# A change to a kernel

A Trainium2 kernel in Tile for eight cores. Each change is traced through the code before it is run; then its result is given, and at the end why.

## The inputs

From the reference program:

~~~python
D_MODEL = 1024
BATCH = 1
SEQ = 2048
DEPTH = 1
HEAD_DIM = 64
MIX_WIDTH = D_MODEL
N_MIXERS = 4
HEADS_PER_MIXER = MIX_WIDTH // (N_MIXERS * HEAD_DIM)
GROUP_WIDTH = HEADS_PER_MIXER * HEAD_DIM
N_HEADS_TOTAL = N_MIXERS * HEADS_PER_MIXER
QUERY_BLOCK = 128
NUM_BUCKETS = 32
REL_MAX_DIST = 2048
DILATED_CONFIGS = ((128, 1), (512, 4), (2048, 16))
SWA_WINDOW = 128
SWA_KV_HEADS = HEADS_PER_MIXER // 2
DIFF_QK_DIM = HEAD_DIM // 2
CMP_LEN = 32
CMP_STRIDE = 16
CMP_HIDDEN = 256
SLC_BLOCK = 64
SLC_TOPK = 16
NSA_WINDOW = 512
NSA_BRANCHES = 3
RMS_EPS = 1e-6
NEG_INF = -1e30
FORCE_SELECT = 1e9
TINY = 1e-30
PROJ_SIZES = (
    GROUP_WIDTH, GROUP_WIDTH, GROUP_WIDTH,
    GROUP_WIDTH, SWA_KV_HEADS * HEAD_DIM, SWA_KV_HEADS * HEAD_DIM,
    GROUP_WIDTH, GROUP_WIDTH, GROUP_WIDTH,
    GROUP_WIDTH, HEAD_DIM, HEAD_DIM, HEAD_DIM, HEAD_DIM, HEAD_DIM, HEAD_DIM,
    HEADS_PER_MIXER * NSA_BRANCHES,
    MIX_WIDTH,
)
PROJ_WIDTH = sum(PROJ_SIZES)
def setup_float32(seed: int = 0) -> dict:
    key = jax.random.key(0)
    ks = jax.random.split(key, 15)
    nrm = lambda k, shape, sc: sc * jax.random.normal(k, shape, jnp.float32)
    return {
        'x': nrm(ks[0], (BATCH, SEQ, D_MODEL), 1.0),
        'rel_bias_table': nrm(ks[1], (NUM_BUCKETS, N_HEADS_TOTAL), 0.5),
        'norm_w': 1.0 + nrm(ks[2], (DEPTH, D_MODEL), 0.02),
        'w_in': nrm(ks[3], (DEPTH, D_MODEL, PROJ_WIDTH), D_MODEL ** -0.5),
        'w_out': nrm(ks[4], (DEPTH, MIX_WIDTH, D_MODEL), MIX_WIDTH ** -0.5),
        'qk_gain': 1.0 + nrm(ks[5], (DEPTH, 8, HEAD_DIM), 0.02),
        'qk_gain_diff': 1.0 + nrm(ks[6], (DEPTH, 2, DIFF_QK_DIM), 0.02),
        'attn_sinks': nrm(ks[7], (DEPTH, HEADS_PER_MIXER), 1.0),
        'diff_lambda': nrm(ks[8], (DEPTH, 4, DIFF_QK_DIM), 0.1),
        'diff_subln': 1.0 + nrm(ks[9], (DEPTH, HEAD_DIM), 0.02),
        'cmp_pos': nrm(ks[10], (DEPTH, 2, CMP_LEN, HEAD_DIM), 0.02),
        'cmp_w1': nrm(ks[11], (DEPTH, 2, CMP_LEN * HEAD_DIM, CMP_HIDDEN), (CMP_LEN * HEAD_DIM) ** -0.5),
        'cmp_b1': nrm(ks[12], (DEPTH, 2, CMP_HIDDEN), 0.02),
        'cmp_w2': nrm(ks[13], (DEPTH, 2, CMP_HIDDEN, HEAD_DIM), CMP_HIDDEN ** -0.5),
        'cmp_b2': nrm(ks[14], (DEPTH, 2, HEAD_DIM), 0.02),
    }
def setup_float32(seed=0):
    import zlib
    import numpy as np
    out = dict(_drawn_inputs(seed))
    spreads = {}
    factors = {'norm_w': 5.385,
     'qk_gain': 8.0,
     'qk_gain_diff': 8.0,
     'attn_sinks': 8.0,
     'diff_lambda': 4.771,
     'diff_subln': 8.0,
     'cmp_pos': 8.0,
     'cmp_b1': 8.0,
     'cmp_b2': 8.0}
    for name, (base, spread) in spreads.items():
        noise = np.random.default_rng([zlib.crc32(name.encode()), seed]).standard_normal(out[name].shape)
        drawn = base * np.exp(spread * noise) if base else spread * noise
        out[name] = __import__('jax').numpy.asarray(drawn.astype(out[name].dtype))
    for name, factor in factors.items():
        out[name] = (out[name] * factor).astype(out[name].dtype)
    return out
def setup_inputs():
    return {k: jnp.asarray(v).astype(jnp.bfloat16) for k, v in setup_float32(0).items()}
~~~

## The kernel

This version passes the check below. Parts that the changes do not touch are left out, as marked.

~~~python
import math
import ml_dtypes
import numpy as np
import concourse.bass as bass
from concourse import mybir
F32 = mybir.dt.float32
BF = mybir.dt.bfloat16
FH = mybir.dt.float16
OP = mybir.AluOpType
AF = mybir.ActivationFunctionType
AX = mybir.AxisListType
RG = [list(range(8))]
NEG = -1e30
EPS = 1e-6
DBG = {}
def input_shard_spec():
    return {}
def _bucket(d):
    n = np.maximum(d, 0)
    nf = np.maximum(n, 1).astype(np.float32)
    large = 16 + (np.log(nf / np.float32(16)) / np.float32(math.log(128.0)) * np.float32(16)).astype(np.int32)
    large = np.minimum(large, 31)
    return np.where(n < 16, n, large)
def _onehot_main():
    z = np.arange(1152)
    d = np.concatenate([2 * (1023 - z), 2 * (1023 - z) + 1])
    oh = np.zeros((38, 2304), np.float32)
    oh[_bucket(d), np.arange(2304)] = 1.0
    oh[32] = np.where(d < 0, NEG, 0)
    oh[33] = np.where(d > 127, NEG, 0)
    oh[34] = np.where(d > 511, NEG, 0)
    w = (d <= 128).astype(int) + ((d % 4 == 0) & (d <= 512)) + ((d % 16 == 0) & (d <= 2048))
    oh[35] = np.where((w == 0) & (d >= 0), NEG, 0)
    lw = np.log(np.maximum(w, 1)).astype(np.float32)
    hi = lw.astype(ml_dtypes.bfloat16).astype(np.float32)
    oh[36] = hi
    oh[37] = lw - hi
    return oh.astype(ml_dtypes.bfloat16)
def _onehot_cmp():
    oh = np.zeros((33, 16, 256), np.float32)
    for rr in range(16):
        k = 125 - np.arange(256)
        d = 16 * k + (16 - rr)
        oh[_bucket(d), rr, np.arange(256)] = 1.0
        oh[32, rr] = np.where(d < 0, NEG, 0)
    return oh.reshape(33, 4096).astype(ml_dtypes.bfloat16)
def _perms():
    I = np.eye(128)
    pk = np.zeros((128, 128))
    ps = np.zeros((128, 128))
# ... lines 51 to 60 left out
def kernel(tc, ins, outs):
    nc = tc.nc
    x, w_in, w_out = ins["x"], ins["w_in"], ins["w_out"]
    out = outs[0]
    pid = nc.partition_id()
    hd = pid // 2
    par = pid % 2
    V, S, G, T, SY = nc.vector, nc.scalar, nc.gpsimd, nc.tensor, nc.sync
    def dbg(name, ap, dtype):
        if name in DBG:
            t = nc.dram_tensor(name, [int(s) for s in ap.shape], dtype)
            SY.dma_start(out=t[tuple(slice(None) for _ in ap.shape)], in_=ap)
    c_oh = nc.inline_tensor(_onehot_main(), name="c_oh")
    c_ohc = nc.inline_tensor(_onehot_cmp(), name="c_ohc")
# ... lines 75 to 82 left out
    eb[np.arange(1024) // 32, np.arange(1024)] = 1
    c_e = nc.inline_tensor(eb.astype(ml_dtypes.bfloat16), name="c_e")
    u = np.arange(64) - 32
    strip = np.zeros((128, 2, 64), np.float32)
# ... lines 87 to 92 left out
    tie = np.stack([1 + (32 - jj) * 2.0**-21, (33 - jj) * 1e-36]).astype(np.float32)
    c_tie = nc.inline_tensor(tie, name="c_tie")
    sel2 = np.zeros((128, 2))
    sel2[33, 0] = 1
    sel2[32, 1] = 1
    c_sel2 = nc.inline_tensor(sel2.astype(ml_dtypes.bfloat16), name="c_sel2")
    vd32 = nc.dram_tensor("vd32", [2304], F32)
    vdb = nc.dram_tensor("vdb", [5, 2304], BF)
    vdc = nc.dram_tensor("vdc", [4, 4096], BF)
    from contextlib import ExitStack
    es = ExitStack()
    cp = es.enter_context(tc.sbuf_pool(name="const", bufs=1))
    ap_ = es.enter_context(tc.sbuf_pool(name="arena", bufs=1))
    pbig = es.enter_context(tc.psum_pool(name="pbig", bufs=2))
    ppt = es.enter_context(tc.psum_pool(name="ppt", bufs=2))
    psm = es.enter_context(tc.psum_pool(name="psm", bufs=2))
    def big():
        return pbig.tile([128, 1024], F32, name="big")
    def ptt():
        return ppt.tile([128, 1024], FH, name="ptt")
    def sml():
        return psm.tile([128, 512], F32, name="sml")
    K = 1024
    R0 = 0
    R1 = R0 + 40 * K
    R2 = R1 + 16 * K
    R3 = R2 + 13 * K
    R4 = R3 + 16 * K
    R5 = R4 + 16 * K
    R6 = R5 + 13 * K
    R7 = R6 + 8 * K + 128
    class Reg:
        def __init__(self, base):
            self.o = base
        def __call__(self, name, shape, dtype, bufs=1):
            n = int(np.prod(shape[1:])) * (4 if dtype == F32 else 2)
            n = (n + 31) // 32 * 32
            t = ap_.tile(shape, dtype, name=name, bufs=bufs, offset=self.o)
            self.o += n * bufs
            return t
    class Ring:
        def __init__(self, reg, name, shape, dtype, bufs):
            self.a = (name, shape, dtype, bufs, reg.o)
            n = int(np.prod(shape[1:])) * (4 if dtype == F32 else 2)
            reg.o += (n + 31) // 32 * 32 * bufs
        def __call__(self):
            name, shape, dtype, bufs, o = self.a
            return ap_.tile(shape, dtype, name=name, bufs=bufs, offset=o)
    perm = cp.tile([128, 6, 128], FH, name="perm")
    permb = cp.tile([128, 128], BF, name="permb")
    RCV = cp.tile([128, 16, 512], FH, name="RCV")
    RCVD = cp.tile([128, 16, 256], FH, name="RCVD")
    RM = cp.tile([128, 16, 64], BF, name="RM")
    BA = cp.tile([128, 768], F32, name="BA")
    BAn = cp.tile([128, 4, 2, 64], F32, name="BAn")
    BB = cp.tile([128, 3, 2, 64], BF, name="BB")
    BC = cp.tile([128, 16, 2, 64], BF, name="BC")
    BD = cp.tile([128, 16, 2, 64], BF, name="BD")
    BW = cp.tile([128, 6, 2, 64], BF, name="BW")
    E = cp.tile([128, 1024], BF, name="E")
    sg = cp.tile([128, 4, 2, 2, 128], FH, name="sg")
    OCT = cp.tile([128, 2, 4, 128], FH, name="OCT")
    sel2t = cp.tile([128, 2], BF, name="sel2t")
    lam = cp.tile([128, 1], F32, name="lam")
    sinkc = cp.tile([128, 1], F32, name="sinkc")
    nsink = cp.tile([128, 1], F32, name="nsink")
    gC = cp.tile([128, 1], F32, name="gC")
    gm = cp.tile([128, 6], F32, name="gm")
    CF = cp.tile([128, 8, 2], F32, name="CF")
    epst = cp.tile([128, 1], F32, name="epst")
    mhalf = cp.tile([128, 1], F32, name="mhalf")
    Id = perm[:, 0, :]
    Pk = perm[:, 1, :]
    Pks = perm[:, 2, :]
    Rev = perm[:, 3, :]
    Pc = perm[:, 4, :]
    r7 = Reg(R7)
    r7x = Reg(R7)
    xt = []
    for hf in range(2):
        t = r7x(f"xt{hf}", [128, 1024], BF)
        SY.dma_start(out=t[:], in_=x[0, bass.ds(pid * 128 + hf * 1024, 128), :])
        xt.append(t)
    r7.o = r7x.o
    S.dma_start(out=perm[:], in_=c_perm[:, :].rearrange("p (a b) -> p a b", a=6))
    xT = r7("xT", [128, 8, 256], FH)
    SD = [Reg(R7 + 1280 * i)(f"SD{i}", [128, 10, 64], FH) for i in range(2)]
    wv = w_in[0].rearrange("(k d) c -> d k c", d=128)
    WT = {}
    def loadw(reg, c0, c1):
        t = reg(f"W{c0}", [128, 8, c1 - c0], BF)
        SY.dma_start(out=t[:], in_=wv[:, :, c0:c1])
        WT[c0] = t
    r0 = Reg(R0)
    loadw(Reg(R4), 2048, 2700)
    loadw(r0, 1280, 2048)
    loadw(r0, 0, 768)
    loadw(r0, 768, 1280)
    V.memset(epst[:], EPS)
    V.memset(mhalf[:], -0.5)
    nw = cp.tile([128, 8], BF, name="nw")
    S.dma_start(out=nw[:], in_=ins["norm_w"][0, :].rearrange("(k d) -> d k", d=128), allow_slow_non_contiguous=True)
    r1 = Reg(R1)
    oh = r1("oh", [38, 2304], BF)
    vbb = r1("vbb", [5, 2304], BF)
    r2 = Reg(r1.o)
    ohc = r2("ohc", [33, 4096], BF)
    vb32 = r2("vb32", [1, 2304], F32)
    vcb = Reg(R1)("vcb", [4, 4096], BF)
    tab = cp.tile([38, 9], BF, name="tab")
    S.dma_start(out=oh[:], in_=c_oh[:, :])
    S.dma_start(out=tab[32:38, :], in_=c_ext[:, :])
    rbt = ins["rel_bias_table"]
    SY.dma_start(out=tab[0:32, 0:4], in_=bass.AP(tensor=rbt[:, :].tensor, offset=hd, ap=[[16, 32], [4, 4]]), allow_slow_non_contiguous=True)
    S.dma_start(out=tab[0:32, 5:9], in_=rbt[:, 12:16], allow_slow_non_contiguous=True)
    S.dma_start(out=ohc[:], in_=c_ohc[:, :])
    V.tensor_copy(out=tab[0:32, 4:5], in_=tab[0:32, 3:4])
    qg = ins["qk_gain"]
    g11 = cp.tile([11, 128], BF, name="g11")
    S.dma_start(out=g11[0:8, :].rearrange("a (b c) -> a b c", b=2), in_=bass.AP(tensor=qg[0].tensor, offset=0, ap=[[64, 8], [0, 2], [1, 64]]))
    S.dma_start(out=g11[8:10, :].rearrange("a (b c) -> a b c", b=4), in_=bass.AP(tensor=ins["qk_gain_diff"][0].tensor, offset=0, ap=[[32, 2], [0, 4], [1, 32]]))
    S.dma_start(out=g11[10:11, :].rearrange("a (b c) -> a b c", b=2), in_=bass.AP(tensor=ins["diff_subln"][:, :].tensor, offset=0, ap=[[64, 1], [0, 2], [1, 64]]))
    posr = cp.tile([32, 2, 64], BF, name="posr")
    S.dma_start(out=posr[:], in_=ins["cmp_pos"][0].rearrange("k l d -> l k d"))
    dl = cp.tile([128, 4, 32], BF, name="dl")
    S.dma_start(out=dl[:], in_=ins["diff_lambda"][0].rearrange("a b -> (a b)").partition_broadcast(128).rearrange("p (a b) -> p a b", a=4))
    sk_b = cp.tile([128, 1], BF, name="sk_b")
    SY.dma_start(out=sk_b[:], in_=ins["attn_sinks"][0, bass.ds(hd, 1)].partition_broadcast(128), allow_slow_non_contiguous=True)
    S.dma_start(out=sel2t[:], in_=c_sel2[:, :])
    G.memset(E[:], 0.0)
    S.dma_start(out=E[0:32, :], in_=c_e[:, :])
    tiet = cp.tile([128, 2, 32], F32, name="tiet")
    S.dma_start(out=tiet[:], in_=c_tie[:, :].rearrange("a b -> (a b)").partition_broadcast(128).rearrange("p (a b) -> p a b", a=2))
    b1 = r7("b1", [128, 512], BF)
    S.dma_start(out=b1[:], in_=ins["cmp_b1"][0].rearrange("a b -> (a b)").partition_broadcast(128))
    b2 = r7("b2", [128, 128], BF)
    S.dma_start(out=b2[:], in_=ins["cmp_b2"][0].rearrange("a b -> (a b)").partition_broadcast(128))
    osq = r7.o
    sqr = Ring(r7, "sq", [128, 640], F32, 2)
    small = es.enter_context(tc.sbuf_pool(name="small", bufs=2))
    def rstd(dst, ss, inv):
        S.activation(dst, ss, AF.Ln, bias=epst[:], scale=inv)
        S.activation(dst, dst, AF.Exp, scale=-0.5)
    nwf = cp.tile([128, 8], F32, name="nwf")
    V.tensor_copy(out=nwf[:], in_=nw[:])
    for hf in range(2):
        junk = big()
        ss = small.tile([128, 1], F32, name="xss")
        S.activation(junk[:], xt[hf][:], AF.Square, accum_out=ss[:])
        rs = small.tile([128, 1], F32, name="xrs")
        rstd(rs[:], ss[:], 1.0 / 1024)
        dg = small.tile([128, 128], FH, name="dg")
        V.tensor_scalar_mul(dg[:], Id, rs[:])
        pt = big()
        for k in range(8):
            T.matmul(pt[:, k * 128 : (k + 1) * 128], lhsT=xt[hf][:, k * 128 : (k + 1) * 128], rhs=dg[:], start=True, stop=True)
        V.tensor_tensor(
            out=xT[:, :, hf * 128 : (hf + 1) * 128],
            in0=pt[:].rearrange("p (k t) -> p k t", k=8),
            in1=nwf[:].unsqueeze(2).broadcast_to([128, 8, 128]),
            op=OP.mult,
        )
    dbg("d_xT", xT[:], FH)
    gps = sml()
    T.matmul(gps[:, 0:11], lhsT=g11[:], rhs=perm[0:11, 0, 0:11], start=True, stop=True)
    T.matmul(gps[:, 64:96], lhsT=posr[:].rearrange("p a b -> p (a b)"), rhs=perm[0:32, 0, 0:32], start=True, stop=True)
    gains = cp.tile([128, 11], F32, name="gains")
    posT = cp.tile([128, 2, 16], F32, name="posT")
    V.tensor_copy(out=gains[:], in_=gps[:, 0:11])
    V.tensor_copy(out=posT[:].rearrange("p a b -> p (a b)"), in_=gps[:, 64:96])
    G.tensor_tensor(out=gm[:, 0:2], in0=gains[:, 0:4:2], in1=gains[:, 1:4:2], op=OP.mult)
    G.tensor_tensor(out=gm[:, 2:5], in0=gains[:, 5:8], in1=gains[:, 4:5].broadcast_to([128, 3]), op=OP.mult)
    G.tensor_tensor(out=gm[:, 5:6], in0=gains[:, 8:9], in1=gains[:, 9:10], op=OP.mult)
    G.tensor_scalar_mul(gm[:, 0:5], gm[:, 0:5], 0.125)
    G.tensor_scalar_mul(gm[:, 5:6], gm[:, 5:6], 32.0**-0.5)
    G.memset(gC[:], 1.0)
    G.tensor_scalar_mul(gC[0:64, :], gains[0:64, 10:11], 1.0 - (0.8 - 0.6 * math.exp(0.0)))
    dlp = cp.tile([128, 2, 32], F32, name="dlp")
    V.tensor_tensor(out=dlp[:], in0=dl[:, 0::2, :], in1=dl[:, 1::2, :], op=OP.mult)
    dls = cp.tile([128, 2], F32, name="dls")
    V.tensor_reduce(out=dls[:], in_=dlp[:], axis=AX.X, op=OP.add)
    dle = cp.tile([128, 2], F32, name="dle")
    S.activation(dle[:], dls[:], AF.Exp)
    G.tensor_tensor(out=lam[:], in0=dle[:, 1:2], in1=dle[:, 0:1], op=OP.subtract)
    G.tensor_scalar(out=lam[:], in0=lam[:], scalar1=1.0, scalar2=-(0.8 - 0.6 * math.exp(0.0)), op0=OP.mult, op1=OP.add)
    G.tensor_copy(out=sinkc[:], in_=sk_b[:])
    G.tensor_scalar_mul(nsink[:], sk_b[:], -1.0)
    for a in range(3):
        ps = big()
        n = min(1024, 2304 - a * 1024)
        for b in range(0, n, 512):
            nn = min(512, n - b)
            T.matmul(ps[0:5, b : b + nn], lhsT=tab[:, 0:5], rhs=oh[:, a * 1024 + b : a * 1024 + b + nn], start=True, stop=True)
        S.copy(out=vbb[:, a * 1024 : a * 1024 + n], in_=ps[0:5, 0:n])
        V.tensor_copy(out=vb32[:, a * 1024 : a * 1024 + n], in_=ps[0:1, 0:n])
    SY.dma_start(out=vd32[:].unsqueeze(0), in_=vb32[:])
    SY.dma_start(out=vdb[:, :], in_=vbb[:])
    for a in range(4):
        ps = big()
        for b in range(2):
            T.matmul(ps[0:4, b * 512 : b * 512 + 512], lhsT=tab[0:33, 5:9], rhs=ohc[:, a * 1024 + b * 512 : a * 1024 + b * 512 + 512], start=True, stop=True)
        S.copy(out=vcb[:, a * 1024 : (a + 1) * 1024], in_=ps[0:4, :])
    SY.dma_start(out=vdc[:, :], in_=vcb[:])
    vdt, vbt, vct = vd32[:].tensor, vdb[:, :].tensor, vdc[:, :].tensor
    def toep(t, off, n):
        return bass.AP(tensor=t, offset=off, ap=[[1, 128], [1, n]])
    oth = 1152 + (1 - par)
    r2 = Reg(R2)
    BCt = r2("BCt", [128, 2, 1024], BF)
    BDt = r2("BDt", [128, 2, 1024], BF)
    BWt = r2("BWt", [128, 2, 384], BF)
    BBt = r2("BBt", [128, 2, 192], BF)
    evn = par * 1152
    odd = (1 - par) * 1153
    SY.dma_start(out=BA[:], in_=toep(vdt, 0, 768))
    gv = lambda ap: ap.rearrange("p (g j) -> p g j", j=64)
    SY.dma_start(out=BAn[:, :, 0, :], in_=bass.AP(tensor=vdt, offset=768, ap=[[1, 128], [64, 4], [1, 64]]))
    SY.dma_start(out=BAn[:, :, 1, :], in_=bass.AP(tensor=vdt, offset=oth + 768, ap=[[1, 128], [64, 4], [1, 64]]))
    SY.dma_start(out=BBt[:, 0, :], in_=toep(vbt, 2304 + 832, 192))
    SY.dma_start(out=BBt[:, 1, :], in_=toep(vbt, oth + (2304 + 832), 192))
    for t, row, lo, n in ((BCt, 2, 0, 1024), (BWt, 4, 640, 384), (BDt, 3, 0, 1024)):
        SY.dma_start(out=t[:, 0, :], in_=toep(vbt, evn + row * 2304 + lo, n))
        SY.dma_start(out=t[:, 1, :], in_=toep(vbt, odd + row * 2304 + lo, n))
    for t, tt in ((BB, BBt), (BC, BCt), (BW, BWt), (BD, BDt)):
        V.tensor_copy(out=t[:].rearrange("p g o j -> p o g j"), in_=tt[:].rearrange("p o (g j) -> p o g j", j=64))
    r5 = Reg(R5)
    ST = [r5(f"ST{hf}", [128, 4, 10, 64], FH) for hf in range(2)]
    gat = cp.tile([128, 2, 12], FH, name="gat")
    def proj(hf, c0, c1):
        ps = big()
        for b in range(c0, c1, 512):
            nn = min(512, c1 - b)
            for k in range(8):
                T.matmul(ps[:, b - c0 : b - c0 + nn], lhsT=xT[:, k, hf * 128 : (hf + 1) * 128], rhs=WT[c0][:, k, b - c0 : b - c0 + nn], start=(k == 0), stop=(k == 7))
        return ps
    def rms(src, nb, w):
        sq = sqr()
        sv = sq[:, 0 : nb * w]
        S.activation(sv, src, AF.Square)
        ss = small.tile([128, 16], F32, name="ss")
        V.tensor_reduce(out=ss[:, 0:nb], in_=sv.rearrange("p (n w) -> p n w", w=w), axis=AX.X, op=OP.add)
        rs = small.tile([128, 16], F32, name="rs")
        rstd(rs[:, 0:nb], ss[:, 0:nb], 1.0 / w)
        return rs
    osk = r7.o
    SKN = r7("SKN", [128, 2, 2, 128], FH)
    SKD = r7("SKD", [128, 2, 256], FH)
    qn = r7("qn", [128, 2, 2, 128], FH)
    RKV = Reg(R6)("RKV", [128, 4112], FH)
    G.memset(RKV[:, 4096:4112], 0.0)
    for hf in range(2):
        ps = proj(hf, 2048, 2700)
        st, sd = ST[hf], SD[hf]
        rs = rms(ps[:, 0:640], 10, 64)
        S.copy(out=sd[:, 4:6, :], in_=ps[:, 256:384].rearrange("p (h d) -> p h d", h=2))
        kvv = ps[:, 384:640].rearrange("p (a k d) -> p a k d", a=2, k=2)
        S.copy(out=sd[:, 8:10, :], in_=kvv[:, :, 1, :])
        V.tensor_tensor(out=sd[:, 6:8, :], in0=kvv[:, :, 0, :], in1=rs[:, 6:10:2].unsqueeze(2).broadcast_to([128, 2, 64]), op=OP.mult)
        V.tensor_tensor(out=sd[:, 0:4, :], in0=ps[:, 0:256].rearrange("p (h d) -> p h d", h=4), in1=rs[:, 0:4].unsqueeze(2).broadcast_to([128, 4, 64]), op=OP.mult)
        G.tensor_copy(out=st[:, :, 5, :], in_=sd[:, 0:4, :])
        th = small.tile([128, 12], F32, name="th")
# ... lines 354 to 359 left out
        pt = ptt()
        T.transpose(pt[:, 0:128], sdf[:, 256:384], Id)
        T.transpose(pt[:, 128:256], sdf[:, 384:512], Pk)
        for a in range(2):
            T.transpose(pt[:, 256 + a * 128 : 384 + a * 128], sdf[:, a * 128 : a * 128 + 128], Rev)
        pv = sml()
        T.matmul(pv[:, 0:128], lhsT=Pk, rhs=sdf[:, 512:640], start=True, stop=True)
        for uu in range(2):
            V.tensor_tensor(
                out=SKN[:, uu, hf, :].rearrange("p (e l) -> p e l", l=16),
                in0=pt[:, 0:128].rearrange("p (e l) -> p e l", l=16),
                in1=posT[:, uu, :].unsqueeze(1).broadcast_to([128, 8, 16]),
                op=OP.add,
            )
        S.copy(out=SKD[:, hf, 0:128], in_=pt[:, 128:256])
        S.copy(out=SKD[:, hf, 128:256], in_=pv[:, 0:128])
        V.tensor_scalar_mul(qn[:, hf, :, :], pt[:, 256:512].rearrange("p (a t) -> p a t", a=2), gm[:, 2:3])
    RK4 = RKV[:, 0:4096].rearrange("p (t r c) -> p t r c", t=4, r=8)
# ... lines 378 to 384 left out
    SND = Reg(R1)("SND", [128, 8, 2, 512], FH)
    for hf in range(2):
        st = ST[hf]
        ps = proj(hf, 1280, 2048)
        rs = rms(ps[:, 0:512], 16, 32)
        for a, slot in ((0, 4), (1, 2)):
            V.tensor_tensor(
                out=st[:, :, slot, :].rearrange("p h (c d) -> p h c d", c=2),
                in0=ps[:, a * 256 : a * 256 + 256].rearrange("p (h c d) -> p h c d", h=4, c=2),
                in1=rs[:, a * 8 : a * 8 + 8].rearrange("p (h c) -> p h c", c=2).unsqueeze(3).broadcast_to([128, 4, 2, 32]),
                op=OP.mult,
            )
        S.copy(out=st[:, :, 9, :], in_=ps[:, 512:768].rearrange("p (h d) -> p h d", h=4))
        ps = proj(hf, 0, 768)
        qk = ps[:, 0:512].rearrange("p (n d) -> p n d", n=8)
        rs = rms(ps[:, 0:512], 8, 64)
        V.tensor_tensor(
            out=st[:, :, 3::-3, :].rearrange("p h a d -> p a h d"),
            in0=ps[:, 0:512].rearrange("p (a h d) -> p a h d", a=2, h=4),
            in1=rs[:, 0:8].rearrange("p (a h) -> p a h", a=2).unsqueeze(3).broadcast_to([128, 2, 4, 64]),
            op=OP.mult,
        )
        S.copy(out=st[:, :, 7, :], in_=ps[:, 512:768].rearrange("p (h d) -> p h d", h=4))
        ps = proj(hf, 768, 1280)
        qk = ps[:, 0:384].rearrange("p (n d) -> p n d", n=6)
        rs = rms(ps[:, 0:384], 6, 64)
        V.tensor_tensor(out=st[:, :, 6, :], in0=qk[:, 0:4, :], in1=rs[:, 0:4].unsqueeze(2).broadcast_to([128, 4, 64]), op=OP.mult)
        for a in range(2):
            V.tensor_tensor(out=st[:, a::2, 1, :], in0=qk[:, 4:6, :], in1=rs[:, 4:6].unsqueeze(2).broadcast_to([128, 2, 64]), op=OP.mult)
        for a in range(2):
            S.copy(out=st[:, a::2, 8, :], in_=ps[:, 384:512].rearrange("p (h d) -> p h d", h=2))
        sf = [st[:, h].rearrange("p a b -> p (a b)") for h in range(4)]
        sn = SND[:, :, hf, :]
        p1 = ptt()
        for h in range(4):
            for p, pp in ((0, Pk), (1, Pks)):
                T.transpose(p1[:, (2 * h + p) * 128 : (2 * h + p + 1) * 128], sf[h][:, 0:128], pp)
        S.copy(out=sn[:, :, 0:128], in_=p1[:].rearrange("p (s c) -> p s c", s=8))
        p2 = ptt()
        for h in range(4):
            T.transpose(p2[:, h * 128 : h * 128 + 128], sf[h][:, 128:256], Pk)
        for h in range(4):
            T.transpose(p2[:, 512 + h * 128 : 640 + h * 128], sf[h][:, 256:384], Pk)
        V.tensor_copy(out=sn[0:64, :, 320:448].rearrange("p (h q) c -> p h q c", q=2), in_=p2[0:64, 0:512].rearrange("p (h c) -> p h c", h=4).unsqueeze(2).broadcast_to([64, 4, 2, 128]))
        S.copy(out=sn[64:128, :, 320:384], in_=p2[64:128, 0:512].rearrange("p (s c) -> p s c", s=8))
        S.copy(out=sn[:, :, 448:512], in_=p2[:, 512:1024].rearrange("p (s c) -> p s c", s=8))
        p3 = ptt()
        for h in range(4):
            T.transpose(p3[:, h * 128 : h * 128 + 128], sf[h][:, 320:448], Pk)
        S.copy(out=sn[64:128, :, 384:448], in_=p3[64:128, 0:512].rearrange("p (s c) -> p s c", s=8))
        pv = big()
        for p, pp in ((0, Pk), (1, Pks)):
            T.matmul(pv[:, p * 512 : p * 512 + 512], lhsT=pp, rhs=st[:, :, 7:9, :], start=True, stop=True)
        V.tensor_copy(out=sn[:, :, 128:256].rearrange("p (h q) c -> p q h c", q=2), in_=pv[:].rearrange("p (q h c) -> p q h c", q=2, h=4))
        pc = sml()
        T.matmul(pc[:, 0:256], lhsT=Pk, rhs=st[:, :, 9, :], start=True, stop=True)
        V.tensor_copy(out=sn[:, :, 256:320].rearrange("p (h q) c -> p h q c", q=2), in_=pc[:, 0:256].rearrange("p (h c) -> p h c", h=4).unsqueeze(2).broadcast_to([128, 4, 2, 64]))
        with tc.collective(replica_groups=RG, shared_outs=[RCV[:, hf * 8 : hf * 8 + 8, :]], sems=1) as cc:
            inc = cc.remote_dma_broadcast_einops(RCV[:, hf * 8 : hf * 8 + 8, :], sn, remote_sem=cc.sems[0], rearrange="R p S c -> S p R c")
            cc.wait_inc(cc.sems[0], inc, acquire=[RCV[:, hf * 8 : hf * 8 + 8, :]])
    dbg("d_RCV", RCV[:], FH)
    r3 = Reg(R3)
    W1 = r3("W1", [128, 32, 256], BF)
    for kv in range(2):
        SY.dma_start(out=W1[kv * 64 : kv * 64 + 64, :, :], in_=ins["cmp_w1"][0, kv].rearrange("(l d) f -> d l f", d=64))
    W2 = r7("W2", [128, 2, 2, 64], BF)
    SY.dma_start(out=W2[:], in_=ins["cmp_w2"][0].rearrange("k (a d) f -> d k a f", a=2))
    BCm = r7("BCm", [128, 2, 4, 128], BF)
    for hf in range(2):
        for tp in range(8):
            SY.dma_start(
                out=BCm[tp * 16 : tp * 16 + 16, hf, :, :],
                in_=bass.AP(tensor=vct, offset=pid * -8 + (120 - 64 * hf + tp), ap=[[256, 16], [4096, 4], [1, 128]]),
            )
    G.memset(BCm[:, :, :, 127:128], NEG)
    MM = cp.tile([128, 2, 2, 32], F32, name="MM")
    ct = c_strip[:, :, :].tensor
    for hf in range(2):
        SY.dma_start(out=MM[:, hf, :, :], in_=bass.AP(tensor=ct, offset=pid * -2 + (32 - 16 * hf), ap=[[128, 128], [64, 2], [1, 32]]))
    tmpm = cp.tile([128, 2, 32], F32, name="tmpm")
    tb = lambda a: tiet[:, a, :].unsqueeze(1).broadcast_to([128, 2, 32])
    G.tensor_tensor(out=tmpm[:], in0=MM[:, :, 0, :], in1=tb(1), op=OP.mult)
    G.tensor_tensor(out=MM[:, :, 1, :], in0=MM[:, :, 1, :], in1=tmpm[:], op=OP.add)
    G.tensor_tensor(out=MM[:, :, 0, :], in0=MM[:, :, 0, :], in1=tb(0), op=OP.mult)
    G.memset(MM[:, :, 0, 0:1], 0.0)
    G.memset(MM[:, :, 1, 0:1], 1e9)
    rc = Reg(R5)
    phk, phv = sml(), sml()
    for kv, ph in ((0, phk), (1, phv)):
        lo = 64 * kv
# ... lines 475 to 479 left out
    for kv, ph in ((0, phk), (1, phv)):
        V.tensor_tensor(out=hb[:, kv * 256 : kv * 256 + 256], in0=ph[:, 0:256], in1=b1[:, kv * 256 : kv * 256 + 256], op=OP.add)
    hg = rc("hg", [128, 512], FH)
    h2 = rc("h2", [128, 512], F32)
    S.activation(h2[:], hb[:], AF.Square)
    V.tensor_scalar(out=h2[:], in0=h2[:], scalar1=0.044715, scalar2=1.0, op0=OP.mult, op1=OP.add)
    V.tensor_tensor(out=h2[:], in0=h2[:], in1=hb[:], op=OP.mult)
    V.tensor_scalar_max(h2[:], h2[:], -50.0)
    S.activation(h2[:], h2[:], AF.Exp, scale=-2.0 * math.sqrt(2.0 / math.pi))
    V.tensor_scalar_add(h2[:], h2[:], 1.0)
    V.reciprocal(h2[:], h2[:])
    V.tensor_tensor(out=hg[:], in0=h2[:], in1=hb[:], op=OP.mult)
    pt = ptt()
    for a in range(4):
        T.transpose(pt[:, a * 128 : a * 128 + 128], hg[:, a * 128 : a * 128 + 128], Id)
    HT = rc("HT", [128, 4, 128], FH)
    V.tensor_copy(out=HT[:], in_=pt[:, 0:512].rearrange("p (a t) -> p a t", a=4))
    pk2 = sml()
    for kv in range(2):
        for a in range(2):
            T.matmul(pk2[:, kv * 64 : kv * 64 + 64], lhsT=HT[:, kv * 2 + a, :], rhs=W2[:, kv, a, :], start=(a == 0), stop=(a == 1))
    kcf = rc("kcf", [128, 128], F32)
    V.tensor_tensor(out=kcf[:], in0=pk2[:, 0:128], in1=b2[:], op=OP.add)
    vcn = rc("vcn", [128, 64], FH)
    G.tensor_copy(out=vcn[:], in_=kcf[:, 64:128])
    kss = cp.tile([128, 1], F32, name="kss")
    kj = rc("kj", [128, 64], F32)
    S.activation(kj[:], kcf[:, 0:64], AF.Square, accum_out=kss[:])
    krs = cp.tile([128, 1], F32, name="krs")
    rstd(krs[:], kss[:], 1.0 / 64)
    kcn = rc("kcn", [128, 2, 64], FH)
    V.tensor_scalar_mul(kcn[:], kcf[:, 0:64].unsqueeze(1).broadcast_to([128, 2, 64]), krs[:])
    pt = ptt()
    T.transpose(pt[:, 0:128], kcn[:].rearrange("p a b -> p (a b)"), Id)
    KC = cp.tile([128, 2, 128], FH, name="KC")
    G.memset(KC[:], 0.0)
    V.tensor_copy(out=KC[0:64, 0, :], in_=pt[0:64, 0:128])
    V.tensor_copy(out=KC[64:128, 1, :], in_=pt[64:128, 0:128])
    dbg("d_KC", KC[:], FH)
    dbg("d_vcn", vcn[:], FH)
    SM = Reg(osk)("SM", [128, 8, 2, 64], BF)
    G.memset(SM[:], 0.0)
    G.tensor_copy(out=permb[:], in_=perm[:, 5, :])
    rsc = Ring(rc, "sc", [128, 4, 128], F32, 1)
    rpg = Ring(rc, "cpg", [128, 4, 128], FH, 1)
    rpgT = Ring(rc, "pgT", [128, 4, 128], FH, 1)
    rocz = Ring(rc, "ocz", [128, 4, 2, 64], FH, 1)
    rimp = Ring(rc, "impc", [128, 128], F32, 1)
    assert rc.o <= R6, rc.o - R6
    for hf in range(2):
        gps = sml()
        T.matmul(gps[:, 0:12], lhsT=Rev, rhs=gat[:, hf, :], start=True, stop=True)
        grv = small.tile([128, 4, 3], F32, name="grv")
        V.tensor_copy(out=grv[:].rearrange("p a b -> p (a b)"), in_=gps[:, 0:12])
        sp = sml()
        for h in range(4):
            T.matmul(sp[:, h * 128 : h * 128 + 128], lhsT=qn[:, hf, h // 2, :], rhs=KC[:, h % 2, :], start=True, stop=True)
        sc = rsc()
        mm = small.tile([128, 4], F32, name="cmm")
        den = small.tile([128, 4], F32, name="cden")
        for h in range(4):
            V.tensor_tensor_reduce(out=sc[:, h, :], in0=sp[:, h * 128 : h * 128 + 128], in1=BCm[:, hf, h, :], scale=-1.0, scalar=1e29, op0=OP.add, op1=OP.min, accum_out=mm[:, h : h + 1])
            S.activation(sc[:, h, :], sc[:, h, :], AF.Exp, bias=mm[:, h : h + 1], scale=-1.0, accum_out=den[:, h : h + 1])
        V.tensor_scalar_max(den[:], den[:], 1e-30)
        rd = small.tile([128, 4], F32, name="crd")
        V.reciprocal(rd[:], den[:])
        rg = small.tile([128, 4], F32, name="crg")
        V.tensor_tensor(out=rg[:], in0=rd[:], in1=grv[:, :, 0], op=OP.mult)
        pg = rpg()
        imp = rimp()
        for h in range(4):
            if h == 0:
                V.tensor_scalar_mul(imp[:], sc[:, h, :], rd[:, h : h + 1])
            else:
                V.scalar_tensor_tensor(out=imp[:], in0=sc[:, h, :], scalar=rd[:, h : h + 1], in1=imp[:], op0=OP.mult, op1=OP.add)
        G.tensor_tensor(out=pg[:], in0=sc[:], in1=rg[:].unsqueeze(2).broadcast_to([128, 4, 128]), op=OP.mult)
        ib = small.tile([128, 32], F32, name="ib")
        V.tensor_reduce(out=ib[:], in_=imp[:].rearrange("p (j c) -> p j c", c=4), axis=AX.X, op=OP.add)
        V.tensor_tensor(out=ib[:, 1:32], in0=ib[:, 1:32], in1=imp[:, 3:124:4], op=OP.add)
        V.tensor_tensor(out=ib[:], in0=ib[:], in1=MM[:, hf, 0, :], op=OP.mult)
        V.tensor_tensor(out=ib[:], in0=ib[:], in1=MM[:, hf, 1, :], op=OP.add)
        m8 = small.tile([128, 8], F32, name="m8")
        V.max(m8[:], ib[:])
        ib2 = small.tile([128, 32], F32, name="ib2")
        V.match_replace(ib2[:], m8[:], ib[:], -3e38)
        m8b = small.tile([128, 8], F32, name="m8b")
        V.max(m8b[:], ib2[:])
        sel = small.tile([128, 32], F32, name="sel")
        V.tensor_scalar(out=sel[:], in0=ib[:], scalar1=m8b[:, 7:8], scalar2=None, op0=OP.is_ge)
        smst = small.tile([128, 4, 34], BF, name="smst")
        V.tensor_scalar(
            out=smst[:, :, 0:32], in0=sel[:].unsqueeze(1).broadcast_to([128, 4, 32]), scalar1=-NEG, scalar2=NEG, op0=OP.mult, op1=OP.add
        )
        V.tensor_copy(out=smst[:, :, 32:34], in_=grv[:, :, 1:3])
        pm = sml()
        for h in range(4):
            T.matmul(pm[0:34, h * 128 : h * 128 + 128], lhsT=smst[:, h, :], rhs=permb[:], start=True, stop=True)
        V.tensor_copy(out=SM[0:34, :, hf, :], in_=pm[0:34, :].rearrange("p (s j) -> p s j", s=8))
        with tc.collective(replica_groups=RG, shared_outs=[RM[:, hf * 8 : hf * 8 + 8, :]], sems=1) as cc:
# ... lines 579 to 581 left out
        for h in range(4):
            T.transpose(pt[:, h * 128 : h * 128 + 128], pg[:, h, :], Id)
        pgT = rpgT()
        S.copy(out=pgT[:], in_=pt[:, 0:512].rearrange("p (a t) -> p a t", a=4))
        po = sml()
        for h in range(4):
            T.matmul(po[:, h * 64 : h * 64 + 64], lhsT=pgT[:, h, :], rhs=vcn[:], start=True, stop=True)
        ocz = rocz()
        G.memset(ocz[:, :, 0, :], 0.0)
        S.copy(out=ocz[:, :, 1, :], in_=po[:, 0:256].rearrange("p (a t) -> p a t", a=4))
        pt = ptt()
        for h in range(4):
            T.transpose(pt[:, h * 128 : h * 128 + 128], ocz[:, h].rearrange("p a b -> p (a b)"), Pc)
        S.copy(out=OCT[:, hf, :, :], in_=pt[:, 0:512].rearrange("p (a t) -> p a t", a=4))
    dbg("d_RM", RM[:], BF)
    dbg("d_OCT", OCT[:], FH)
    loadw(Reg(R4), 2700, 3724)
    rg1 = Reg(R1)
    rth = Ring(rg1, "th2", [128, 512], F32, 2)
    rsgt = Ring(rg1, "sgt", [128, 4, 2, 2, 64], FH, 2)
    for f in range(2):
        sgt = rsgt()
        for blk in range(2):
            ps = sml()
            for k in range(8):
                T.matmul(ps[:], lhsT=xT[:, k, f * 128 : f * 128 + 128], rhs=WT[2700][:, k, blk * 512 : blk * 512 + 512], start=(k == 0), stop=(k == 7))
            th2 = rth()
            S.activation(th2[:], ps[:], AF.Tanh, scale=0.5)
            for m in range(2):
                hv = lambda ap: ap[:, m * 256 : m * 256 + 256].rearrange("p (h d) -> p h d", h=4)
                V.scalar_tensor_tensor(out=sgt[:, :, blk, m, :], in0=hv(th2), scalar=1.0, in1=hv(ps), op0=OP.add, op1=OP.mult)
        pt = ptt()
        for h in range(4):
            for blk in range(2):
                T.transpose(pt[:, (h * 2 + blk) * 128 : (h * 2 + blk + 1) * 128], sgt[:, h, blk].rearrange("p m d -> p (m d)"), Pk)
        S.copy(out=sg[:, :, :, f, :], in_=pt[:].rearrange("p (h b c) -> p h b c", h=4, b=2))
    dbg("d_sg", sg[:], FH)
    rq = Reg(R2)
    qA, qB, qC1, qC2, qDs, qDw = [rq(n, [128, 8, 2, 64], FH) for n in ("qA", "qB", "qC1", "qC2", "qDs", "qDw")]
    assert rq.o <= R3
    rg_ = Reg(osq)
    MG = rg_("MG", [128, 8, 2, 64], BF)
    VFA = rg_("VFA", [128, 6, 64], FH)
    WO = Reg(R3)("WO", [128, 4, 2, 1024], BF)
    rx = Reg(R7)
    xr = [rx(f"xr{i}", [128, 1024], BF) for i in range(2)]
    for t, lo, hi in ((qA, 64, 128), (qB, 0, 64), (qC1, 32, 128), (qC2, 0, 128), (qDs, 64, 128), (qDw, 0, 64)):
        G.memset(t[:] if hi - lo != 64 else t[lo:hi], 0.0)
    RQ = RCV[:].rearrange("p (i two) c -> p i two c", two=2)
    for hf in range(2):
# ... lines 632 to 643 left out
        VS_ = RCV[:, hf * 8 : hf * 8 + 2 * nk, 128:192].rearrange("p (k two) c -> p k two c", two=2)
        G.tensor_copy(out=VFA[0:64, hf * 4 : hf * 4 + nk, :], in_=VS_[0:64, :, 0, :])
        G.tensor_copy(out=VFA[64:128, hf * 4 : hf * 4 + nk, :], in_=VS_[0:64, :, 1, :])
    for hf in range(2):
        iv = slice(hf * 4, hf * 4 + 4)
        G.tensor_copy(out=MG[:, iv], in_=RM[:].rearrange("p (i two) c -> p i two c", two=2)[:, iv, ::-1, :])
# ... lines 650 to 652 left out
        V.tensor_copy(out=CF[:, iv, :], in_=pgt[:, 0:8].rearrange("p (i a) -> p i a", a=2))
# ... lines 654 to 670 left out
    def attn(i, qt, pieces, vt, init, osl, dsl, mask=None):
        Sb, P, PT = rSb(), rP(), rPT()
        mx = small.tile([128, 4], F32, name="mx", bufs=4)
# ... lines 674 to 702 left out
    E3 = E[:].rearrange("p (g j) -> p g j", g=16)
    def span(R, c0, ga, gb, bias, b0, masked=False):
        res = []
        for g0 in range(ga, gb, 8):
            g1 = min(gb, g0 + 8)
            mms = []
            for g in range(g0, g1, 4):
                ge = min(g1, g + 4)
                mr = E3[:, g:ge, :].unsqueeze(2).broadcast_to([128, ge - g, 2, 64]) if masked else None
                mms.append(((g - g0) * 128, (ge - g) * 128, R[:, g:ge, c0 : c0 + 128], mr))
            bb = bias[:, b0 + g0 - ga : b0 + g1 - ga].rearrange("p g o j -> p (g o j)")
            res.append((mms, (g1 - g0) * 128, bb))
        return res
    rr = Reg(R6)
    OR = [rr(f"OR{hf}", [128, 8, 2, 64], FH) for hf in range(2)]
    SO = [rr(f"SO{hf}", [128, 8, 2, 64], FH) for hf in range(2)]
    OUTG = [Reg(R4)("OUTG0", [128, 8, 1024], BF), Reg(R1)("OUTG1", [128, 8, 1024], BF)]
    held = {}
    def main(i):
        OPs = sml()[:, 0:320].rearrange("p (a b) -> p a b", a=5)
        dn = small.tile([128, 5], F32, name="dn")
# ... lines 724 to 734 left out
        esk = small.tile([128, 1], F32, name="esk")
# ... lines 736 to 740 left out
        G.tensor_tensor(out=dn[:, 1:2], in0=dn[:, 1:2], in1=esk[:], op=OP.add)
        rf = small.tile([128, 5], F32, name="rf")
        V.reciprocal(rf[:], dn[:])
        On = small.tile([128, 3, 64], F32, name="On", bufs=5)
        O16 = small.tile([128, 4, 64], FH, name="O16", bufs=5)
        V.tensor_tensor(out=On[:], in0=OPs[:, 2:5, :], in1=rf[:, 2:5].unsqueeze(2).broadcast_to([128, 3, 64]), op=OP.mult)
        V.tensor_tensor(out=O16[:, 0:2, :], in0=OPs[:, 0:2, :], in1=rf[:, 0:2].unsqueeze(2).broadcast_to([128, 2, 64]), op=OP.mult)
        oc = small.tile([128, 64], F32, name="oc")
        V.scalar_tensor_tensor(out=oc[:], in0=On[:, 1, :], scalar=lam[:], in1=On[:, 0, :], op0=OP.mult, op1=OP.add)
        ocj = small.tile([128, 64], F32, name="ocj")
        oss = small.tile([128, 1], F32, name="oss")
        S.activation(ocj[:], oc[:], AF.Square, accum_out=oss[:])
        ors = small.tile([128, 1], F32, name="ors")
        G.tensor_scalar(out=ors[:], in0=oss[:], scalar1=1.0 / 64, scalar2=EPS, op0=OP.mult, op1=OP.add)
        G.tensor_tensor(out=ors[:], in0=ors[:], in1=mhalf[:], op=OP.pow)
        G.tensor_scalar_mul(O16[:, 2, :], oc[:], ors[:])
        held[i] = (On, O16)
    def sel(i):
        On, O16 = held[i]
        OPs = sml()[:, 0:64]
        dn = small.tile([128, 1], F32, name="dns")
        attn(i, qDs, span(RCVD, 0, 0, 2 * i + 2, BD, 14 - 2 * i, True), [RCVD[:, g, 128:192] for g in range(2 * i + 2)], 1e29, OPs, dn[:], mask=MG[:, i].rearrange("p a b -> p (a b)"))
        rf = small.tile([128, 1], F32, name="rfs")
        V.reciprocal(rf[:], dn[:])
        G.tensor_tensor(out=rf[:], in0=rf[:], in1=CF[:, i, 1:2], op=OP.mult)
        ow = small.tile([128, 64], F32, name="ow")
        G.tensor_scalar_mul(ow[:], On[:, 2, :], CF[:, i, 0:1])
        V.scalar_tensor_tensor(out=O16[:, 3, :], in0=OPs, scalar=rf[:], in1=ow[:], op0=OP.mult, op1=OP.add)
# ... lines 769 to 772 left out
        S.copy(out=SO[hf][:, r : r + 2, 0, :], in_=pt[:, 0:128].rearrange("p (r j) -> p r j", r=2))
        V.tensor_scalar_mul(SO[hf][:, r : r + 2, 1, :], pt[:, 128:256].rearrange("p (r j) -> p r j", r=2), gC[:])
    def exch_o(hf):
        with tc.collective(replica_groups=RG, shared_outs=[OR[hf][:]], sems=1) as cc:
            inc = cc.remote_dma_broadcast_einops(
                OR[hf][:].rearrange("p r a b -> p r (a b)"), SO[hf][:].rearrange("p r a b -> p r (a b)"), remote_sem=cc.sems[0], rearrange="R p S c -> S p R c"
            )
            cc.wait_inc(cc.sems[0], inc, acquire=[OR[hf][:]])
        dbg(f"d_OR{hf}", OR[hf][:], FH)
# ... lines 782 to 792 left out
        ps = big()
# ... lines 794 to 821 left out
~~~

## The check

Each version is built for the chip and then run in the instruction-level simulator with its race detector on. The run must end, and the outputs must be finite and agree with the reference within bounds. A version can fail by a data race, a semaphore race, a deadlock, NaN or inf, wrong values, a read of memory that it has not written, or a refusal by the build. The simulator fills memory that was never written with NaN and refuses most reads of bytes that still belong to an earlier tile. Tile gives a tile its slot at its first write; tiles of one tag take their slots in the order in which the code first writes them, while other ready work may be reordered; a deadlock over slots is found when the kernel is built.

## Change 1, to the kernel above

~~~diff
--- before.py
+++ after.py
@@ -166,6 +166,7 @@
     Pks = perm[:, 2, :]
     Rev = perm[:, 3, :]
     Pc = perm[:, 4, :]
+    r1 = Reg(R1)
     r7 = Reg(R7)
     r7x = Reg(R7)
     xt = []
@@ -174,6 +175,7 @@
         SY.dma_start(out=t[:], in_=x[0, bass.ds(pid * 128 + hf * 1024, 128), :])
         xt.append(t)
     r7.o = r7x.o
+    S.preload_act_table_set("natural_log_exp_and_others")
     S.dma_start(out=perm[:], in_=c_perm[:, :].rearrange("p (a b) -> p a b", a=6))
     xT = r7("xT", [128, 8, 256], FH)
     SD = [Reg(R7 + 1280 * i)(f"SD{i}", [128, 10, 64], FH) for i in range(2)]
@@ -190,15 +192,11 @@
     loadw(r0, 768, 1280)
     V.memset(epst[:], EPS)
     V.memset(mhalf[:], -0.5)
-    nw = cp.tile([128, 8], BF, name="nw")
+    nw = r1("nw", [128, 8], BF)
     S.dma_start(out=nw[:], in_=ins["norm_w"][0, :].rearrange("(k d) -> d k", d=128), allow_slow_non_contiguous=True)
-    r1 = Reg(R1)
     oh = r1("oh", [38, 2304], BF)
-    vbb = r1("vbb", [5, 2304], BF)
-    r2 = Reg(r1.o)
+    r2 = Reg(R2)
     ohc = r2("ohc", [33, 4096], BF)
-    vb32 = r2("vb32", [1, 2304], F32)
-    vcb = Reg(R1)("vcb", [4, 4096], BF)
     tab = cp.tile([38, 9], BF, name="tab")
     S.dma_start(out=oh[:], in_=c_oh[:, :])
     S.dma_start(out=tab[32:38, :], in_=c_ext[:, :])
@@ -208,25 +206,25 @@
     S.dma_start(out=ohc[:], in_=c_ohc[:, :])
     V.tensor_copy(out=tab[0:32, 4:5], in_=tab[0:32, 3:4])
     qg = ins["qk_gain"]
-    g11 = cp.tile([11, 128], BF, name="g11")
-    S.dma_start(out=g11[0:8, :].rearrange("a (b c) -> a b c", b=2), in_=bass.AP(tensor=qg[0].tensor, offset=0, ap=[[64, 8], [0, 2], [1, 64]]))
-    S.dma_start(out=g11[8:10, :].rearrange("a (b c) -> a b c", b=4), in_=bass.AP(tensor=ins["qk_gain_diff"][0].tensor, offset=0, ap=[[32, 2], [0, 4], [1, 32]]))
-    S.dma_start(out=g11[10:11, :].rearrange("a (b c) -> a b c", b=2), in_=bass.AP(tensor=ins["diff_subln"][:, :].tensor, offset=0, ap=[[64, 1], [0, 2], [1, 64]]))
-    posr = cp.tile([32, 2, 64], BF, name="posr")
-    S.dma_start(out=posr[:], in_=ins["cmp_pos"][0].rearrange("k l d -> l k d"))
-    dl = cp.tile([128, 4, 32], BF, name="dl")
-    S.dma_start(out=dl[:], in_=ins["diff_lambda"][0].rearrange("a b -> (a b)").partition_broadcast(128).rearrange("p (a b) -> p a b", a=4))
+    g11 = r1("g11", [11, 128], BF)
+    G.dma_start(out=g11[0:8, :].rearrange("a (b c) -> a b c", b=2), in_=bass.AP(tensor=qg[0].tensor, offset=0, ap=[[64, 8], [0, 2], [1, 64]]))
+    G.dma_start(out=g11[8:10, :].rearrange("a (b c) -> a b c", b=4), in_=bass.AP(tensor=ins["qk_gain_diff"][0].tensor, offset=0, ap=[[32, 2], [0, 4], [1, 32]]))
+    G.dma_start(out=g11[10:11, :].rearrange("a (b c) -> a b c", b=2), in_=bass.AP(tensor=ins["diff_subln"][:, :].tensor, offset=0, ap=[[64, 1], [0, 2], [1, 64]]))
+    posr = r1("posr", [32, 2, 64], BF)
+    G.dma_start(out=posr[:], in_=ins["cmp_pos"][0].rearrange("k l d -> l k d"))
+    dl = r1("dl", [128, 4, 32], BF)
+    G.dma_start(out=dl[:], in_=ins["diff_lambda"][0].rearrange("a b -> (a b)").partition_broadcast(128).rearrange("p (a b) -> p a b", a=4))
     sk_b = cp.tile([128, 1], BF, name="sk_b")
     SY.dma_start(out=sk_b[:], in_=ins["attn_sinks"][0, bass.ds(hd, 1)].partition_broadcast(128), allow_slow_non_contiguous=True)
-    S.dma_start(out=sel2t[:], in_=c_sel2[:, :])
+    G.dma_start(out=sel2t[:], in_=c_sel2[:, :])
     G.memset(E[:], 0.0)
-    S.dma_start(out=E[0:32, :], in_=c_e[:, :])
+    G.dma_start(out=E[0:32, :], in_=c_e[:, :])
     tiet = cp.tile([128, 2, 32], F32, name="tiet")
-    S.dma_start(out=tiet[:], in_=c_tie[:, :].rearrange("a b -> (a b)").partition_broadcast(128).rearrange("p (a b) -> p a b", a=2))
+    G.dma_start(out=tiet[:], in_=c_tie[:, :].rearrange("a b -> (a b)").partition_broadcast(128).rearrange("p (a b) -> p a b", a=2))
     b1 = r7("b1", [128, 512], BF)
-    S.dma_start(out=b1[:], in_=ins["cmp_b1"][0].rearrange("a b -> (a b)").partition_broadcast(128))
+    G.dma_start(out=b1[:], in_=ins["cmp_b1"][0].rearrange("a b -> (a b)").partition_broadcast(128))
     b2 = r7("b2", [128, 128], BF)
-    S.dma_start(out=b2[:], in_=ins["cmp_b2"][0].rearrange("a b -> (a b)").partition_broadcast(128))
+    G.dma_start(out=b2[:], in_=ins["cmp_b2"][0].rearrange("a b -> (a b)").partition_broadcast(128))
     osq = r7.o
     sqr = Ring(r7, "sq", [128, 640], F32, 2)
     small = es.enter_context(tc.sbuf_pool(name="small", bufs=2))
@@ -267,32 +265,44 @@
     G.tensor_scalar_mul(gm[:, 5:6], gm[:, 5:6], 32.0**-0.5)
     G.memset(gC[:], 1.0)
     G.tensor_scalar_mul(gC[0:64, :], gains[0:64, 10:11], 1.0 - (0.8 - 0.6 * math.exp(0.0)))
-    dlp = cp.tile([128, 2, 32], F32, name="dlp")
+    dlp = r1("dlp", [128, 2, 32], F32)
     V.tensor_tensor(out=dlp[:], in0=dl[:, 0::2, :], in1=dl[:, 1::2, :], op=OP.mult)
-    dls = cp.tile([128, 2], F32, name="dls")
+    dls = r1("dls", [128, 2], F32)
     V.tensor_reduce(out=dls[:], in_=dlp[:], axis=AX.X, op=OP.add)
-    dle = cp.tile([128, 2], F32, name="dle")
+    dle = r1("dle", [128, 2], F32)
     S.activation(dle[:], dls[:], AF.Exp)
     G.tensor_tensor(out=lam[:], in0=dle[:, 1:2], in1=dle[:, 0:1], op=OP.subtract)
     G.tensor_scalar(out=lam[:], in0=lam[:], scalar1=1.0, scalar2=-(0.8 - 0.6 * math.exp(0.0)), op0=OP.mult, op1=OP.add)
     G.tensor_copy(out=sinkc[:], in_=sk_b[:])
     G.tensor_scalar_mul(nsink[:], sk_b[:], -1.0)
-    for a in range(3):
-        ps = big()
-        n = min(1024, 2304 - a * 1024)
-        for b in range(0, n, 512):
-            nn = min(512, n - b)
-            T.matmul(ps[0:5, b : b + nn], lhsT=tab[:, 0:5], rhs=oh[:, a * 1024 + b : a * 1024 + b + nn], start=True, stop=True)
-        S.copy(out=vbb[:, a * 1024 : a * 1024 + n], in_=ps[0:5, 0:n])
-        V.tensor_copy(out=vb32[:, a * 1024 : a * 1024 + n], in_=ps[0:1, 0:n])
-    SY.dma_start(out=vd32[:].unsqueeze(0), in_=vb32[:])
-    SY.dma_start(out=vdb[:, :], in_=vbb[:])
-    for a in range(4):
-        ps = big()
-        for b in range(2):
-            T.matmul(ps[0:4, b * 512 : b * 512 + 512], lhsT=tab[0:33, 5:9], rhs=ohc[:, a * 1024 + b * 512 : a * 1024 + b * 512 + 512], start=True, stop=True)
-        S.copy(out=vcb[:, a * 1024 : (a + 1) * 1024], in_=ps[0:4, :])
-    SY.dma_start(out=vdc[:, :], in_=vcb[:])
+    pv = sml()
+    for c in range(18):
+        T.matmul(pv[:, c * 5 : c * 5 + 5], lhsT=oh[:, c * 128 : c * 128 + 128], rhs=tab[:, 0:5], start=True, stop=True)
+    vall = r1("vall", [128, 5, 18], BF)
+    pvv = pv[:, 0:90].rearrange("p (c m) -> p m c", m=5)
+    V.tensor_copy(out=vall[:], in_=pvv)
+    vlo = r1("vlo", [128, 18], BF)
+    V.tensor_tensor(out=vlo[:], in0=pvv[:, 0, :], in1=vall[:, 0, :], op=OP.subtract)
+    pw = sml()
+    T.matmul(pw[0:72, 0:128], lhsT=vall[:, 1:5, :].rearrange("p m c -> p (m c)"), rhs=Id, start=True, stop=True)
+    T.matmul(pw[0:18, 128:256], lhsT=vall[:, 0, :], rhs=Id, start=True, stop=False)
+    T.matmul(pw[0:18, 128:256], lhsT=vlo[:], rhs=Id, start=False, stop=True)
+    vbb = r1("vbb", [72, 128], BF)
+    V.tensor_copy(out=vbb[:], in_=pw[0:72, 0:128])
+    vb32 = r1("vb32", [18, 128], F32)
+    V.tensor_copy(out=vb32[:], in_=pw[0:18, 128:256])
+    SY.dma_start(out=vd32[:].rearrange("(c p) -> c p", p=128), in_=vb32[:])
+    SY.dma_start(out=vdb[1:5, :].rearrange("m (c p) -> (m c) p", p=128), in_=vbb[:])
+    pv = sml()
+    for c in range(32):
+        T.matmul(pv[:, c * 4 : c * 4 + 4], lhsT=ohc[:, c * 128 : c * 128 + 128], rhs=tab[0:33, 5:9], start=True, stop=True)
+    vac = r1("vac", [128, 4, 32], BF)
+    V.tensor_copy(out=vac[:], in_=pv[:, 0:128].rearrange("p (c m) -> p m c", m=4))
+    pw = sml()
+    T.matmul(pw[:, 0:128], lhsT=vac[:].rearrange("p m c -> p (m c)"), rhs=Id, start=True, stop=True)
+    vcb = r1("vcb", [128, 128], BF)
+    V.tensor_copy(out=vcb[:], in_=pw[:, 0:128])
+    SY.dma_start(out=vdc[:, :].rearrange("m (c p) -> (m c) p", p=128), in_=vcb[:])
     vdt, vbt, vct = vd32[:].tensor, vdb[:, :].tensor, vdc[:, :].tensor
     def toep(t, off, n):
         return bass.AP(tensor=t, offset=off, ap=[[1, 128], [1, n]])
@@ -506,7 +516,8 @@
     kj = rc("kj", [128, 64], F32)
     S.activation(kj[:], kcf[:, 0:64], AF.Square, accum_out=kss[:])
     krs = cp.tile([128, 1], F32, name="krs")
-    rstd(krs[:], kss[:], 1.0 / 64)
+    G.tensor_scalar(out=krs[:], in0=kss[:], scalar1=1.0 / 64, scalar2=EPS, op0=OP.mult, op1=OP.add)
+    G.tensor_tensor(out=krs[:], in0=krs[:], in1=mhalf[:], op=OP.pow)
     kcn = rc("kcn", [128, 2, 64], FH)
     V.tensor_scalar_mul(kcn[:], kcf[:, 0:64].unsqueeze(1).broadcast_to([128, 2, 64]), krs[:])
     pt = ptt()
~~~

### Trace

1. The hunks in order.
 - `r1 = Reg(R1)` moves up, ahead of `r7`.
 - `S.preload_act_table_set("natural_log_exp_and_others")` is added on the scalar queue.
 - `nw` moves from `const` to R1. `ohc` moves to R2. The old `vbb`, `vb32` and `vcb` allocations go.
 - `g11`, `posr` and `dl` move to R1. Their loads, and those of `sel2t`, `E`, `tiet`, `b1` and `b2`, go to the GpSimd queue.
 - `dlp`, `dls` and `dle` move to R1.
 - The bias vectors are now built with positions on partitions, in `sml` tiles `pv`, `pw`, `pv`, `pw`, then turned by `Id`. Only rows 1 to 4 of `vdb` are written.
 - `krs` is computed on GpSimd with `pow`.

2. R1 space, in bytes in allocation order: nw 32, oh 4608, g11 256, posr 256, dl 256, dlp 256, dls 32, dle 32, vall 192 (180 rounded), vlo 64, vbb 256, vb32 512, vac 256, vcb 256. The sum is 7264, under the 16384 to R2. `ohc` is 4096 × 2 = 8192 from R2, under 13312. The weights at R0 take 12288 + 12288 + 8192 = 32768, under 40960, so they do not reach R1. Nothing in R1 overlaps another live tile.

3. Do later tiles take these bytes too early? `BCt` (4096) and `BDt` (4096) at R2 cover exactly `ohc`. The last reads of `ohc` are the 32 matmuls into the second `pv`, ahead of the BCt loads in the code. `SND` at R1 covers 16384 bytes, thus all fourteen R1 tiles. Their last readers are the `nwf` copy, the `gps` matmuls, the `lam` subtraction, the transposing matmuls and the three stores. All come before the first write into `SND`, which follows the gathering of `RKV`. Each of these tiles has a reader, and none of those readers needs `SND` or `BCt`, so the slot waits form no cycle.

4. First product, `T.matmul(pv[:, c * 5 : c * 5 + 5], lhsT=oh[:, c * 128 : c * 128 + 128], rhs=tab[:, 0:5])`. K = 38, M = 128, N = 5. For c = 0 the columns are 0 to 4 and z = 0..127; for c = 9, columns 45 to 49 and z = 1152..1279; for c = 17, columns 85 to 89 and z = 2176..2303. All 90 columns are written. Each matmul has `start=True`, which by the Trainium skill's PSUM page clears written-bits over the bank, not data; since each group is a single matmul, earlier columns keep their results. `tab` is complete: rows 0:32 in columns 0:4 and 5:9 by load, column 4 by the copy, and rows 32:38 by `c_ext`.

5. `pvv` has shape [128, 5, 18] with `pvv[p, m, c]` = column 5c + m. `vall[p, m, c]` is its bf16 value, the same rounding that the removed `S.copy` into bf16 `vbb` made. `vlo` has one PSUM input and one SBUF input, both starting at partition 0, legal on VectorE.

6. Turning. `vall[:, 1:5, :]` gives 72 contiguous columns, order (m c). `pw[0:72, 0:128]` therefore has row (m−1)·18 + c and column p. The store is `vdb[1:5, :].rearrange("m (c p) -> (m c) p", p=128)`; a row of 2304 is 18 × 128, so m and c merge at one step of 128. First row: m = 1, c = 0, offset 2304. Last: row 71, offset 2304 + 71·128 = 11392, ending at 11520 = 5 × 2304. Shapes and order agree.

7. Accumulation in `pw`: does the second `start=True` spoil a sum? The 72-row product is already finished and has no later matmul. The second group, `pw[0:18, 128:256]`, starts, sets its bits, and the `vlo` product with `start=False` adds. No matmul with `start=True` falls between them, and TensorE keeps matmuls in program order. The sum is hi + lo.

8. Precision of `vd32`. It used to hold the fp32 PSUM value; now it holds hi + lo with two bf16 parts, some 16 bits. For biases of order 1 the error is about 1e-5, far below the fp16 rounding of queries and keys. Masked entries: the product of the bf16 −1e30 dominates the sum, hi is that number, lo is 0.

9. Can −1e30 make NaN against the fp16 `Id`? Products are −1e30·1 and −1e30·0, finite in the fp32 accumulation. Mixing bf16 with fp16 operands already occurs in `lhsT=g11[:]` against `perm` and in `lhsT=xT`, `rhs=WT`. No fp16 result holds −1e30: `vbb` and `vcb` are bf16, `vb32` fp32.

10. Row 0 of `vdb` is never written now. Is it read? BBt reads from 2304 + 832, and with `oth` from 1152 or 1153 further. The others start at row·2304 with row 2, 3 or 4. The smallest offset is 3136, above 2304. The largest in-row offset is 1153 + 127 + 1023 = 2303, so no read crosses into another row either. `vd32` is written whole: 18 × 128 = 2304.

11. Compressed bias: c = 0 writes columns 0..3, c = 16 columns 64..67, c = 31 columns 124..127. `vac` [128, 4, 32] flattens to 128 columns in (m c) order, `pw[:, 0:128]` has row 32m + c, and the store view of `vdc` has the same order, since 4096 = 32 × 128. The K = 33 slices match on both operands.

12. `sml` has two slots. gps and the first pv take them; pw takes one that is free again, from gps after `gains` and `posT` are copied or from the first pv after `vlo`, and the second pv and the second pw likewise each take one that an earlier tile has released. Each release depends only on earlier code. Each tile is a 2 KiB bank, so engines meet in one bank only through tracked accesses of one tile, or where a later tile takes the slot after the earlier one's release.

13. DMA moves. None of the GpSimd loads casts or transposes, and all last dimensions are contiguous. `G.memset(E[:], 0.0)` then `G.dma_start(out=E[0:32, :])`: queue order alone would not show that the memset has landed, but both write the tile `E`, and Tile orders that write after write by semaphore. The removed stores took their own waits with them; the new `vd32`, `vdb` and `vdc` stores touch the same DRAM tensors as the Toeplitz loads.

14. `krs`: GpSimd operands are SBUF [128, 1]; `mhalf` is set by `V.memset(mhalf[:], -0.5)` long before. (kss/64 + EPS)^−0.5 is what Ln and Exp computed, the same form as `ors` in `main`. The read of the preceding GpSimd result is on the same partitions and tracked.

15. The table preload touches no tile. The ScalarE page says that set holds exp and ln; functions outside it get their own load from the compiler back end. The Trainium skill does not say how this builder call behaves, so it is a small open risk.

16. Weighing: no step leaves a fault. The riskiest new access is the read of `vdb` with row 0 unwritten, closed by `toep(vbt, 2304 + 832, 192)` and the row offsets of 2 and above. The version is expected to pass, with the preload call as the remaining uncertainty.

Verdict before the run: it passes the check (chance of passing: 84 in 100).

### Result

The version passed the check.

## Why change 1 passed

A near version deadlocked:

~~~text
concourse.bass_interp.DeadlockException: Deadlock detected!
Tile ocz_972 (needed by I-973, InstMemset from kernel.py::601) is waiting for a slot of tag 'offset=114816 bytes=1024 bufs=1 align_bytes=32' of pool 'arena' (bufs=1); all of that tag's slots are held by ocz_893.
Tile g11_169 (needed by I-170, InstDMACopy from kernel.py::210) is waiting for a slot of tag 'offset=45600 bytes=256 bufs=1 align_bytes=32' of pool 'arena' (bufs=1); live tiles on the bytes of that tag's free slots: ohc_161.
[cut]
~~~

From that version to this one:

~~~diff
--- before.py
+++ after.py
@@ -196,5 +196,5 @@
     S.dma_start(out=nw[:], in_=ins["norm_w"][0, :].rearrange("(k d) -> d k", d=128), allow_slow_non_contiguous=True)
     oh = r1("oh", [38, 2304], BF)
-    r2 = Reg(r1.o)
+    r2 = Reg(R2)
     ohc = r2("ohc", [33, 4096], BF)
     tab = cp.tile([38, 9], BF, name="tab")
~~~

The place most easily broken is the address of `ohc`. Arena tiles sit at fixed offsets, and `r1` now keeps growing after `ohc` is allocated: `g11`, `posr`, `dl` and nine more tiles follow. `r2 = Reg(R2)` puts `ohc` at 57344 to 65536. The `r1` tiles run from 40960 to 48224, so they share no byte with it.

In the near version `r2 = Reg(r1.o)` gave `ohc` the offset 40960 + 32 + 4608 = 45600, and the next `r1` tile, `g11`, got the same offset. The message names this pair: `g11_169` waits at offset 45600 for `ohc_161`. `ohc` is filled first and is freed only after its 32 matmuls into the second `pv`. That tile comes after `gps` in the `sml` tag, and `gps` is first written by the matmul that reads `g11`. The cycle closes and no program results. The `ocz_972` line is likely downstream.

The earlier kernel also had `r2 = Reg(r1.o)`. There it was safe from this because `r1` allocated nothing after `vbb`, and `g11` lived in `const`.

The rule comes from the code's explicit offsets and the message: a tile needs its bytes free before its first write.

On a chip. No chip run of this version is shown, and a pass in the simulator leaves that open.

The trace in hindsight. The forecast was right. Step 2 decided it: its sum of 7264 bytes recounts correctly, and `ohc` starts 16384 above R1, so the overlap of the near version is excluded. Steps 3 and 12 add the release order of the arena and `sml` slots.

Step 4 is false in "z = 1152..1279" for c = 9 and "z = 2176..2303" for c = 17. Those are column indices of `oh`. Since `z = np.arange(1152)`, they are z = 0..127 and z = 1024..1151 of the second half. The column counts and the conclusion stand.

The pass settles, in the simulator, the doubt of step 15 about the preload call. In step 3 the claim that the first write into `SND` follows the gathering of `RKV` leans partly on left-out lines. Its list of last readers is also incomplete: `oh` is last read by the 18 matmuls into the first `pv`, and `dl`, `dlp` and `dls` by the product, the reduction and the `Exp` ahead of the `lam` subtraction. These too come before `SND` in the code, so the conclusion stands.

To carry over. When tiles move into a region addressed by a running offset, check that no other allocator was started from that offset earlier: later tiles of the first can then land on the second's live bytes, and a reader order that needs the later tile first deadlocks.
